# A change to a kernel

A Trainium2 kernel in Tile for eight cores. Each change is traced through the code before it is run; then its result is given, and at the end why.

## The inputs

From the reference program:

~~~python
D_MODEL = 4096
BATCH = 1
SEQ = 256
DEPTH = 1
HEAD_DIM = 128
DILATED_GROUPS = ((128, 1), (512, 4), (2048, 16))
N_GROUPS = len(DILATED_GROUPS)
HEADS_PER_GROUP = D_MODEL // 512
N_HEADS = HEADS_PER_GROUP * N_GROUPS
QKV_WIDTH = N_HEADS * HEAD_DIM
ATTN_WIDTH = HEADS_PER_GROUP * HEAD_DIM
FOURIER_WIDTH = D_MODEL // 2
FOURIER_GROUPS = 8
FOURIER_GROUP_DIM = FOURIER_WIDTH // FOURIER_GROUPS
N_BRANCHES = 2
ROPE_THETA = 10000.0
NORM_EPS = 1e-6
NEG_INF = -1e30
IN_SPLITS = (QKV_WIDTH, QKV_WIDTH, QKV_WIDTH, ATTN_WIDTH, FOURIER_WIDTH, FOURIER_WIDTH, N_BRANCHES * D_MODEL)
IN_WIDTH = sum(IN_SPLITS)
kernel_name = "hybrid_dilated_attn_fnet_gated_block"
_drawn_inputs = setup_float32
def setup_float32(seed: int = 0) -> dict:
    key = jax.random.key(0)
    ks = jax.random.split(key, 9)
    f32 = jnp.float32
    x = jax.random.normal(ks[0], (BATCH, SEQ, D_MODEL), f32)
    norm_gain = 1.0 + 0.02 * jax.random.normal(ks[1], (DEPTH, D_MODEL), f32)
    w_in = jax.random.normal(ks[2], (DEPTH, D_MODEL, IN_WIDTH), f32) * D_MODEL ** -0.5
    gate_bias = 0.01 * jax.random.normal(ks[3], (DEPTH, N_BRANCHES * D_MODEL), f32)
    w_branch_attn = jax.random.normal(ks[4], (DEPTH, ATTN_WIDTH, D_MODEL), f32) * ATTN_WIDTH ** -0.5
    w_branch_fourier = jax.random.normal(ks[5], (DEPTH, FOURIER_WIDTH, D_MODEL), f32) * FOURIER_WIDTH ** -0.5
    w_out = jax.random.normal(ks[6], (DEPTH, D_MODEL, D_MODEL), f32) * D_MODEL ** -0.5
    final_norm_gain = 1.0 + 0.02 * jax.random.normal(ks[7], (D_MODEL,), f32)
    return {"x": x, "norm_gain": norm_gain, "w_in": w_in, "gate_bias": gate_bias,
            "w_branch_attn": w_branch_attn, "w_branch_fourier": w_branch_fourier,
            "w_out": w_out, "final_norm_gain": final_norm_gain}
def setup_float32(seed=0):
    import zlib
    import numpy as np
    out = dict(_drawn_inputs(seed))
    spreads = {}
    factors = {'norm_gain': 8.0, 'gate_bias': 41.931, 'final_norm_gain': 7.981}
    for name, (base, spread) in spreads.items():
        noise = np.random.default_rng([zlib.crc32(name.encode()), seed]).standard_normal(out[name].shape)
        drawn = base * np.exp(spread * noise) if base else spread * noise
        out[name] = __import__('jax').numpy.asarray(drawn.astype(out[name].dtype))
    for name, factor in factors.items():
        out[name] = (out[name] * factor).astype(out[name].dtype)
    return out
def setup_inputs():
    return {k: jnp.asarray(v).astype(jnp.bfloat16) for k, v in setup_float32(0).items()}
~~~

## The kernel

This version passes the check below.

~~~python
import numpy as np
import ml_dtypes
import concourse.bass as bass
from concourse import mybir
from concourse.replica_groups import get_cc_xor_peer_info, get_hbm_peer
BF = mybir.dt.bfloat16
F16 = mybir.dt.float16
F32 = mybir.dt.float32
ALU = mybir.AluOpType
ACTF = mybir.ActivationFunctionType
PSUM = bass.MemoryType.PSUM
P = 128
S = 256
D = 4096
KT = D // P
WSUM = 4
CH = 2
PE = mybir.EngineType.PE
SP = mybir.EngineType.SP
DVE = mybir.EngineType.DVE
ACT = mybir.EngineType.Activation
POOL = mybir.EngineType.Pool
SCALE = 128 ** -0.5
EPS = 1e-6
GROUP = [list(range(8))]
def input_shard_spec():
    every = ("core_a", "core_b", "hbm")
    return {
        "w_branch_attn": (None, None, every),
        "w_branch_fourier": (None, None, every),
        "w_out": (None, None, every),
        "final_norm_gain": (every,),
    }
def _constants():
    pos = np.arange(S, dtype=np.float64)
    inv = 10000.0 ** (-np.arange(64) * 2.0 / 128.0)
    ang = pos[None, :] * inv[:, None]
    cos = np.concatenate([np.cos(ang), np.cos(ang)], 0)
    sin = np.concatenate([-np.sin(ang), np.sin(ang)], 0)
    rope = np.stack([cos, sin], 1)
    f = 2 * np.pi * np.outer(pos, pos) / S
    c, s = np.cos(f), np.sin(f)
    d1 = np.concatenate([c, s], 1) / 16.0
    dft = d1.reshape(2, P, 512).transpose(1, 0, 2)
    d = pos[:, None] - pos[None, :]
    band = np.where(np.abs(d) <= 64, 0.0, -1e30).reshape(2, P, S).transpose(1, 0, 2)
    comb = np.stack([np.where(d[0:P, 0:16] % m == 0, 0.0, -1e30) for m in (4, 16)], 1)
    mask = np.concatenate([band.reshape(P, 512), comb.reshape(P, 32)], 1)
    ident = np.eye(P)
    return {
        "rope": rope.reshape(P, 512).astype(np.float16),
        "dft": dft.reshape(P, 1024).astype(np.float16),
        "mask": mask.astype(ml_dtypes.bfloat16),
        "ident": ident.astype(np.float16),
    }
def kernel(tc, ins, outs):
    nc = tc.nc
    pid = nc.sync.partition_id()
    odd = pid % 2
    pair = pid // 2
    x = ins["x"][0]
    w_in = ins["w_in"][0]
    out = outs[0][0]
    const = {k: nc.inline_tensor(v, name="const_" + k) for k, v in _constants().items()}
    w_a = w_in[:, 0:6144].rearrange("(kt p) (t c) -> p kt t c", p=P, c=1024)
    w_b = w_in[:, 6144:10240].rearrange("(kt p) (t c) -> p kt t c", p=P, c=1024)
    w_uz = w_in[:, 10240:14336].rearrange("(kt p) (t c) -> p kt t c", p=P, c=2048)
    w_g = w_in[:, 14336:22528].rearrange("(kt p) (t c) -> p kt t c", p=P, c=4096)
    def rsqrt(ap):
        nc.scalar.activation(ap, ap, ACTF.Sqrt)
        nc.vector.reciprocal(ap, ap)
    def gather(dst, src):
        with tc.collective(replica_groups=GROUP, shared_outs=[dst], sems=1) as cc:
            cc.remote_dma_broadcast_einops(dst, src, remote_sem=cc.sems[0], repeat="R p f -> S p R f")
            cc.wait_inc(cc.sems[0], 16, acquire=[dst])
    with (
        tc.tile_pool(name="keep", bufs=1) as keep,
        tc.tile_pool(name="gw", bufs=3) as gpool,
        tc.tile_pool(name="work", bufs=2) as work,
        tc.tile_pool(name="ps", bufs=1, space=PSUM) as ps,
        tc.manual_schedule(engines={PE, SP, DVE, ACT}),
    ):
        def bank(b, shape, dtype=F32, name="ps"):
            return ps.tile(shape, dtype, name=f"{name}_b{b}", tag=f"{name}_b{b}", offset=2048 * b)
        gain32 = keep.tile([P, KT], F32, name="gain32")
        xh = keep.tile([P, KT, S], F16, name="xh")
        rope = keep.tile([P, 2, S], F32, name="rope")
        dft = keep.tile([P, 2, 512], F16, name="dft")
        mask = keep.tile([P, 544], BF, name="mask")
        ident = keep.tile([P, P], F16, name="ident")
        gain_rows = keep.tile([KT, P], BF, name="gain_rows")
        gbias = keep.tile([P, 8], BF, name="gbias")
        hbias = keep.tile([P, 8], F32, name="hbias")
        fgain = keep.tile([P, 512], BF, name="fgain")
        xres = keep.tile([P, 2, 512], BF, name="xres")
        ones = keep.tile([P, P], BF, name="ones")
        rstd = keep.tile([P, 512], F32, name="rstd")
        rcol = keep.tile([P, 2], F32, name="rcol")
        rcol4 = keep.tile([P, 2], F32, name="rcol4")
        stage = keep.tile([P, 2, 5, S], F16, name="stage")
        full = keep.tile([P, 10, S], F16, name="full")
        usb = keep.tile([P, 2, S], F16, name="usb")
        silf = keep.tile([P, 512], F32, name="silf")
        sila = keep.tile([P, S], F32, name="sila")
        tg = keep.tile([P, 8, S], F32, name="tg")
        oa = keep.tile([P, S], BF, name="oa")
        yf = keep.tile([P, 512], BF, name="yf")
        oa_all = keep.tile([P, 8, S], BF, name="oa_all")
        yf_all = keep.tile([P, 8, 512], BF, name="yf_all")
        warm = work.tile([P, 512], BF, name="warm", tag="w2", bufs=5)
        xsum = keep.tile([P, 4, KT // 2, P], F16, name="xsum")
        nc.vector.memset(warm[:], 0.0)
        nc.vector.memset(ones[:], 1.0)
        nc.scalar.dma_start(out=gain_rows[:], in_=ins["norm_gain"][0].rearrange("(kt p) -> kt p", p=P))
        nc.scalar.dma_start(out=ident[:], in_=const["ident"][:])
        wp = bank(7, [P, 512], name="warm")
        def warm_up(n):
            for i in range(n):
                nc.tensor.matmul(wp[:], lhsT=warm[:, 0:P], rhs=warm[:], start=True, stop=True)
        warm_up(5)
        gp = bank(6, [P, KT], name="gain")
        nc.tensor.matmul(gp[:], lhsT=gain_rows[:], rhs=ident[0:KT, 0:KT], start=True, stop=True)
        nc.vector.tensor_copy(gain32[:], gp[:])
        warm_up(2)
        gw = []
        def load_gate_unit(u):
            g = gpool.tile([P, KT, S], BF, name="gw", tag="gw")
            gw.append(g)
            for q in range(8):
                nc.sync.dma_start(
                    out=g[:, q * 4:(q + 1) * 4, :],
                    in_=w_b[:, q * 4:(q + 1) * 4, bass.ds(odd * 2 + 1, 1), bass.ds(pair * S, S)].rearrange("p k t c -> p (k t) c") if u == 0
                    else w_g[:, q * 4:(q + 1) * 4, (u - 1) // 2, bass.ds(pid * 512 + (u - 1) % 2 * S, S)],
                )
        with (
            tc.tile_pool(name="w1", bufs=6) as w1pool,
            tc.tile_pool(name="xt", bufs=3) as xtpool,
        ):
            acc = xtpool.tile([P, 1024], F32, name="acc", bufs=1)
            rope16 = xtpool.tile([P, 2, S], F16, name="rope16", bufs=1)
            parts2 = xtpool.tile([P, 2, S], BF, name="parts2", bufs=1)
            pb = [bank(b, [P, 512], name="p1") for b in range(6)]
            ssb = None
            def load_x(c, lo, hi, xt):
                nc.scalar.dma_start(out=xt[:, lo:hi, :], in_=x[:, (c * 4 + lo) * P:(c * 4 + hi) * P], transpose=True)
            def use_x(c, xt):
                for j in range(4):
                    kt = c * 4 + j
                    nc.vector.tensor_scalar(
                        out=xh[:, kt, :], in0=xt[:, j, :], scalar1=gain32[:, kt:kt + 1], scalar2=None, op0=ALU.mult
                    )
                if c >= 4:
                    lo, hi = xh[:, (c - 4) * 4:(c - 3) * 4, :], xh[:, c * 4:(c + 1) * 4, :]
                    sums4 = [xsum[:, i, (c - 4) * 4:(c - 3) * 4, :] for i in range(4)]
                    for i, a, b in (
                        (0, lo[:, :, P:S], lo[:, :, 0:P]), (1, hi[:, :, P:S], sums4[0]),
                        (2, hi[:, :, P:S], lo[:, :, P:S]), (3, hi[:, :, 0:P], sums4[1]),
                    ):
                        nc.vector.tensor_tensor(out=sums4[i], in0=a, in1=b, op=ALU.subtract)
                sq = xtpool.tile([P, 1024], F32, name="sq", bufs=1)
                nc.scalar.activation(sq[:], xt[:].rearrange("p a b -> p (a b)"), ACTF.Square)
                if c == 0:
                    nc.gpsimd.tensor_copy(acc[:], sq[:])
                else:
                    nc.gpsimd.tensor_tensor(out=acc[:], in0=acc[:], in1=sq[:], op=ALU.add)
            xts = {}
            def fetch_x(c):
                xts[c] = xtpool.tile([P, 4, S], BF, name="xt")
                load_x(c, 0, 4, xts[c])
            for c in range(KT // CH):
                if c == 0:
                    xts[0] = xtpool.tile([P, 4, S], BF, name="xt")
                    load_x(0, 0, 2, xts[0])
                    load_x(0, 2, 4, xts[0])
                    use_x(0, xts[0])
                    fetch_x(1)
                elif c % 2 == 1 and c <= 13:
                    use_x((c + 1) // 2, xts[(c + 1) // 2])
                    if c <= 11:
                        fetch_x((c + 3) // 2)
                w1 = w1pool.tile([P, CH, 1536], BF, name="w1")
                for j in range(CH):
                    kt = c * CH + j
                    nc.sync.dma_start(
                        out=w1[:, j, 0:768].rearrange("p (t c) -> p t c", c=S), in_=w_a[:, kt, bass.ds(odd * 3, 3), bass.ds(pair * S, S)]
                    )
                    nc.sync.dma_start(
                        out=w1[:, j, 768:1024].rearrange("p (t c) -> p t c", c=S), in_=w_b[:, kt, bass.ds(odd * 2, 1), bass.ds(pair * S, S)]
                    )
                    nc.sync.dma_start(
                        out=w1[:, j, 1024:1536].rearrange("p (t c) -> p t c", c=S), in_=w_uz[:, kt, :, bass.ds(pid * S, S)]
                    )
                if c == 12:
                    nc.sync.dma_start(out=rope16[:], in_=const["rope"][:].rearrange("p (a b) -> p a b", a=2))
                for j in range(CH):
                    kt = c * CH + j
                    first, last = kt == 0, kt == KT - 1
                    for t in range(10):
                        off = t * P if t < 8 else 1280 + (t - 8) * P
                        b = t // 2
                        nc.tensor.matmul(
                            pb[b][:, (t % 2) * S:(t % 2 + 1) * S], lhsT=w1[:, j, off:off + P], rhs=xh[:, kt, :],
                            start=first and t % 2 == 0, stop=last and t % 2 == 1, skip_group_check=True,
                        )
                    for t in range(2):
                        nc.tensor.matmul(
                            pb[5][:, t * S:(t + 1) * S], lhsT=xh[:, kt, t * P:(t + 1) * P], rhs=w1[:, j, 1024:1280],
                            start=first and t == 0, stop=last and t == 1, skip_group_check=True,
                        )
                    if kt == 28:
                        nc.vector.tensor_tensor(out=acc[:, 0:512], in0=acc[:, 0:512], in1=acc[:, 512:1024], op=ALU.add)
                        nc.vector.tensor_tensor(out=acc[:, 0:256], in0=acc[:, 0:256], in1=acc[:, 256:512], op=ALU.add)
                        ssb = bank(7, [P, 512], name="ss")
                        nc.vector.tensor_copy(parts2[:, 0, :], acc[:, 0:256])
                        nc.vector.tensor_tensor(out=parts2[:, 1, :], in0=acc[:, 0:256], in1=parts2[:, 0, :], op=ALU.subtract)
                        for i in range(2):
                            nc.tensor.matmul(ssb[:, 0:256], lhsT=ones[:], rhs=parts2[:, i, :], start=i == 0, stop=i == 1, skip_group_check=True)
                        for t in range(2):
                            for i in range(2):
                                nc.tensor.matmul(
                                    ssb[:, 256 + t:257 + t], lhsT=parts2[:, i, t * P:(t + 1) * P], rhs=ones[:, 0:1],
                                    start=False, stop=i == 1, skip_group_check=True,
                                )
                        nc.vector.tensor_scalar(out=rstd[:, 0:256], in0=ssb[:, 0:256], scalar1=1.0 / D, scalar2=EPS, op0=ALU.mult, op1=ALU.add)
                        nc.vector.tensor_scalar(out=rcol[:], in0=ssb[:, 256:258], scalar1=1.0 / D, scalar2=EPS, op0=ALU.mult, op1=ALU.add)
                        rsqrt(rstd[:, 0:256])
                        rsqrt(rcol[:])
                        nc.vector.tensor_scalar(out=rcol4[:], in0=rcol[:], scalar1=0.25, scalar2=None, op0=ALU.mult)
                        nc.vector.tensor_copy(rstd[:, 256:512], rstd[:, 0:256])
                        for i in range(2):
                            nc.vector.tensor_tensor(out=rope[:, i, :], in0=rope16[:, i, :], in1=rstd[:, 0:256], op=ALU.mult)
            load_gate_unit(0)
            nc.sync.dma_start(out=dft[:], in_=const["dft"][:].rearrange("p (a b) -> p a b", a=2))
            nc.sync.dma_start(out=mask[:], in_=const["mask"][:])
            for t in range(2):
                nc.sync.dma_start(
                    out=gbias[:, t * 4:(t + 1) * 4],
                    in_=ins["gate_bias"][0].rearrange("(t c) -> t c", t=2)[t, bass.ds(pid * 512, 512)].rearrange("(m p) -> p m", p=P),
                )
            load_gate_unit(1)
        flat = stage[:].rearrange("p t b s -> p (t b s)")
        pt = flat[:, 0:6 * S].rearrange("p (j s) -> p j s", j=6)
        vtok = flat[:, 6 * S:9 * S].rearrange("p (j s) -> p j s", j=6)
        with tc.tile_pool(name="wb", bufs=1) as wb:
            w_bf = wb.tile([P, 16, 512], BF, name="w_bf")
            w_ba = wb.tile([P, 8, 512], BF, name="w_ba")
            w_o = [wb.tile([P, 16, 512], BF, name="w_o0")]
            load_gate_unit(2)
            load_gate_unit(3)
            for t in range(2):
                nc.sync.dma_start(out=xres[:, t, :], in_=x[t * P:(t + 1) * P, bass.ds(pid * 512, 512)])
            nc.sync.dma_start(out=fgain[:], in_=ins["final_norm_gain"][:].partition_broadcast(P))
            load_gate_unit(4)
            w_o.append(gpool.tile([P, 16, 512], BF, name="w_o1", tag="gw"))
            def load(dst, src, c0):
                for c in range(0, dst.shape[1], 2):
                    nc.sync.dma_start(out=dst[:, c:c + 2, :], in_=src.rearrange("(kt p) n -> p kt n", p=P)[:, c0 + c:c0 + c + 2, :])
            load(w_bf, ins["w_branch_fourier"][0], 0)
            load(w_ba, ins["w_branch_attn"][0], 0)
            load(w_o[0], ins["w_out"][0], 0)
            load(w_o[1][:, 0:8, :], ins["w_out"][0], 16)
            nc.vector.tensor_scalar(out=hbias[:], in0=gbias[:], scalar1=0.5, scalar2=None, op0=ALU.mult)
            H = KT // 2
            wsum = {}
            def weight_sum(u, i):
                g = gw[u]
                a11, a12, a21, a22 = g[:, 0:H, 0:P], g[:, H:KT, 0:P], g[:, 0:H, P:S], g[:, H:KT, P:S]
                if i == 3:
                    (nc.vector if u == 0 else nc.gpsimd).tensor_tensor(out=a21, in0=a11, in1=a21, op=ALU.subtract)
                    return
                t = wb.tile([P, H, P], F16, name="wsum", tag="wsum", bufs=WSUM)
                wsum[u, i] = t
                x0, x1, op = (
                    (a21, a22, ALU.add), (wsum.get((u, 0)), a11, ALU.subtract), (a12, wsum.get((u, 1)), ALU.subtract),
                )[i]
                engine = nc.vector
                engine.tensor_tensor(out=t[:], in0=x0[:] if i == 1 else x0, in1=x1[:] if i == 2 else x1, op=op)
            ready = []
            def gate_sums():
                u, px, py = ready.pop(0)
                e = work.tile([P, 4, P], F32, name="e", tag="w2", bufs=5)
                if u == 0:
                    gn = None
                    quarter = [stage[:, i // 2, 4, i % 2 * P:(i % 2 + 1) * P] for i in range(4)]
                else:
                    gn = work.tile([P, 512], F32, name="gn", tag="w2", bufs=5)
                    quarter = [gn[:, i * P:(i + 1) * P] for i in range(4)]
                nc.scalar.copy(e[:, 0, :], px[:, 0, :])
                for o, i0, i1 in (
                    (e[:, 1, :], e[:, 0, :], px[:, 1, :]), (quarter[0], e[:, 0, :], py[:, 0, :]),
                    (e[:, 2, :], e[:, 1, :], px[:, 2, :]), (e[:, 3, :], e[:, 1, :], py[:, 1, :]),
                    (quarter[1], e[:, 2, :], px[:, 3, :]), (quarter[3], e[:, 2, :], py[:, 1, :]),
                    (quarter[2], e[:, 3, :], py[:, 2, :]),
                ):
                    nc.vector.tensor_tensor(out=o, in0=i0, in1=i1, op=ALU.add)
                if u > 0:
                    nc.vector.tensor_tensor(out=gn[:], in0=gn[:], in1=rstd[:], op=ALU.mult)
                return u, gn
            def gate_out(u, gn):
                for m in range(2):
                    mm = 2 * (u - 1) + m
                    nc.scalar.activation(tg[:, mm, :], gn[:, m * S:(m + 1) * S], ACTF.Tanh, bias=hbias[:, mm:mm + 1], scale=0.5)
            def gate_steps():
                for u in range(5):
                    g = gw[u]
                    px = bank((6, 5)[u % 2], [P, 4, P], name=f"g{u}x")
                    py = bank((7, 4)[u % 2], [P, 3, P], name=f"g{u}y")
                    a11, a12, a21, a22 = g[:, 0:H, 0:P], g[:, H:KT, 0:P], g[:, 0:H, P:S], g[:, H:KT, P:S]
                    products = (
                        (px, 0, a11, xh[:, 0:H, 0:P]), (py, 0, a12, xh[:, H:KT, 0:P]), (py, 2, a22, xsum[:, 3]),
                        (px, 2, (u, 0), xsum[:, 0]), (px, 1, (u, 1), xsum[:, 1]), (px, 3, (u, 2), xh[:, H:KT, P:S]),
                        (py, 1, a21, xsum[:, 2]),
                    )
                    for n, (acc_bank, slot, w, xs) in enumerate(products):
                        w = wsum[w][:] if isinstance(w, tuple) else w
                        for kt in range(H):
                            nc.tensor.matmul(
                                acc_bank[:, slot, :], lhsT=w[:, kt, :], rhs=xs[:, kt, :],
                                start=n < 2 and kt == 0, stop=n >= 5 and kt == H - 1, skip_group_check=True,
                            )
                            if n == 6 and kt == H - 1:
                                ready.append((u, px, py))
                            if kt % 4 == 3:
                                yield
            steps = gate_steps()
            def gates(n):
                for _ in range(n):
                    next(steps, None)
            for i in range(4):
                weight_sum(0, i)
            gates(4)
            for t in range(2):
                nc.scalar.activation(usb[:, t, :], pb[5][:, t * S:(t + 1) * S], ACTF.Copy, scale=rcol[:, t:t + 1])
            nc.vector.tensor_tensor(out=silf[:], in0=pb[4][:], in1=rstd[:], op=ALU.mult)
            def two(ap):
                return ap.rearrange("p (a b) -> p a b", a=2)
            for b in range(3):
                sw = work.tile([P, 512], F32, name="sw", tag="w2", bufs=5)
                t1 = work.tile([P, 512], F32, name="t1", tag="w2", bufs=5)
                nc.scalar.copy(sw[0:64, :], pb[b][64:128, :])
                nc.scalar.copy(sw[64:128, :], pb[b][0:64, :])
                nc.vector.tensor_tensor(out=two(t1[:]), in0=two(pb[b][:]), in1=rope[:, 0:1, :].broadcast_to([P, 2, S]), op=ALU.mult)
                nc.gpsimd.tensor_tensor(out=two(sw[:]), in0=two(sw[:]), in1=rope[:, 1:2, :].broadcast_to([P, 2, S]), op=ALU.mult)
                nc.vector.tensor_tensor(out=stage[:, :, b, :], in0=two(t1[:]), in1=two(sw[:]), op=ALU.add)
                if b == 1:
                    weight_sum(1, 0)
                    weight_sum(1, 3)
            nc.scalar.copy(stage[:, :, 3, :], two(pb[3][:]))
            weight_sum(1, 1)
            weight_sum(1, 2)
            gates(24)
            gate_sums()
            with tc.collective(replica_groups=GROUP, shared_outs=[full[:]], sems=1, alternate_barrier_sems=True) as cc:
                for arm in tc.SwitchCoreId([POOL], n=128):
                    me = arm.logical % 2
                    peer = get_hbm_peer(arm.pa)
                    mine = full[:, me * 5:me * 5 + 5, :]
                    cc.remote_dma(
                        mine, stage[:, 1 - me, :, :], remote_sem=cc.sems[0],
                        pid=peer.peer_pid, routing_id=peer.peer_routing_id, dma_engine_mask=peer.peer_dma_mask & 0x00FF,
                    )
                    cc.remote_dma(
                        mine, stage[:, me, :, :], remote_sem=cc.sems[0],
                        pid=arm.pa.pnc, routing_id=arm.pa.rid, dma_engine_mask=0xFF00,
                    )
                cc.wait_inc(cc.sems[0], 16, acquire=[full[:]])
            th = work.tile([P, 512], F32, name="th", tag="w2", bufs=5)
            nc.scalar.activation(th[:], silf[:], ACTF.Tanh, scale=0.5)
            nc.vector.scalar_tensor_tensor(out=silf[:], in0=th[:], scalar=1.0, in1=silf[:], op0=ALU.add, op1=ALU.mult)
            gates(14)
            pq = work.tile([P, 2, S], F16, name="pq", bufs=1)
            for ct in range(2):
                fp = bank((0, 1)[ct], [P, S], name="fp")
                for st in range(2):
                    for k0, k1, d0 in ((0, 129, 0), (129, 256, S + 1)):
                        nc.tensor.matmul(
                            fp[:, k0:k1], lhsT=usb[:, st, ct * P:(ct + 1) * P], rhs=dft[:, st, d0:d0 + k1 - k0],
                            start=st == 0 and k0 == 0, stop=st == 1 and k0 > 0, skip_group_check=True,
                        )
                nc.scalar.activation(pq[:, ct, :], fp[:], ACTF.Copy, scale=0.25)
            weight_sum(2, 0)
            weight_sum(2, 3)
            gates(8)
            yt = bank(2, [P, 2, S], name="yt")
            for c2 in range(2):
                for h, (k0, k1) in enumerate(((0, 129), (129, 256))):
                    for ct in range(2):
                        nc.tensor.matmul(
                            yt[:, c2, k0:k1], lhsT=dft[:, ct, h * S + c2 * P:h * S + (c2 + 1) * P], rhs=pq[:, ct, k0:k1],
                            start=c2 == 0 and h == 0 and ct == 0, stop=c2 == 1 and h == 1 and ct == 1, skip_group_check=True,
                        )
            even = work.tile([P, 2, S], F32, name="even", tag="w2", bufs=5)
            full_y = work.tile([P, 2, S], F32, name="full_y", tag="w2", bufs=5)
            nc.scalar.copy(even[:, :, 0:129], yt[:, :, 0:129])
            nc.scalar.copy(full_y[:, :, 0:129:128], yt[:, :, 0:129:128])
            nc.vector.tensor_tensor(out=full_y[:, :, 1:128], in0=even[:, :, 1:128], in1=yt[:, :, 129:256], op=ALU.subtract)
            nc.vector.tensor_tensor(out=full_y[:, :, 255:128:-1], in0=even[:, :, 1:128], in1=yt[:, :, 129:256], op=ALU.add)
            nc.vector.tensor_tensor(out=yf[:], in0=full_y[:].rearrange("p a b -> p (a b)"), in1=silf[:], op=ALU.mult)
            gather(yf_all[:], yf[:])
            weight_sum(2, 1)
            weight_sum(2, 2)
            gates(8)
            unit1 = gate_sums()
            gates(14)
            gate_out(*unit1)
            vt = bank(3, [P, 6, P], F16, name="vt")
            for g in range(3):
                for t in range(2):
                    nc.tensor.transpose(vt[:, g * 2 + t, :], full[:, (3, 4, 8)[g], t * P:(t + 1) * P], ident[:])
            for t in range(2):
                by_half = [v.rearrange("p (g t) c -> p t g c", t=2)[:, t] for v in (vtok, vt[:])]
                nc.scalar.activation(by_half[0], by_half[1], ACTF.Copy, scale=rcol4[:, t:t + 1])
            scs = []
            for t in range(2):
                if t == 1:
                    gates(3)
                sc = bank((0, 2)[t], [P, 768], name="sc")
                for g in range(3):
                    nc.tensor.matmul(
                        sc[:, g * S:(g + 1) * S], lhsT=full[:, g, t * P:(t + 1) * P], rhs=full[:, 5 + g, :],
                        start=g != 1, stop=g != 0, skip_group_check=True,
                    )
                scs.append(sc)
            pns = []
            for t in range(2):
                sm = work.tile([P, 768], F32, name="sm", tag="w3", bufs=2)
                mx = work.tile([P, 4], F32, name="mx")
                pn = work.tile([P, 768], F16, name="pn")
                nc.vector.tensor_tensor(out=sm[:, 0:S], in0=scs[t][:, 0:S], in1=mask[:, t * S:(t + 1) * S], op=ALU.add)
                nc.vector.tensor_tensor(
                    out=sm[:, S:768].rearrange("p (g a b) -> p g a b", g=2, b=16),
                    in0=scs[t][:, S:768].rearrange("p (g a b) -> p g a b", g=2, b=16),
                    in1=mask[:, 512:544].rearrange("p (g a b) -> p g a b", g=2, a=1).broadcast_to([P, 2, 16, 16]), op=ALU.add,
                )
                if t == 1:
                    nc.vector.reciprocal(pns[0][1][:, 3:4], pns[0][1][:, 2:3])
                    nc.scalar.activation(pns[0][0][:], pns[0][2][:], ACTF.Copy, scale=pns[0][1][:, 3:4])
                nc.vector.reduce_max(mx[:, 0:1], sm[:], axis=mybir.AxisListType.X)
                nc.vector.tensor_scalar(out=mx[:, 1:2], in0=mx[:, 0:1], scalar1=-SCALE, scalar2=None, op0=ALU.mult)
                nc.scalar.activation(sm[:], sm[:], ACTF.Exp, bias=mx[:, 1:2], scale=SCALE, accum_out=mx[:, 2:3])
                pns.append((pn, mx, sm))
            weight_sum(3, 0)
            weight_sum(3, 3)
            nc.vector.reciprocal(mx[:, 3:4], mx[:, 2:3])
            nc.scalar.activation(pn[:], sm[:], ACTF.Copy, scale=mx[:, 3:4])
            weight_sum(3, 1)
            gates(13)
            unit2 = gate_sums()
            weight_sum(3, 2)
            gates(14)
            for t in range(2):
                tr = bank((0, 2)[t], [P, 6, P], F16, name="tr")
                for j in range(6):
                    nc.tensor.transpose(tr[:, j, :], pns[t][0][:, j * P:(j + 1) * P], ident[:])
                nc.scalar.copy(pt[:, :, t * P:(t + 1) * P], tr[:])
                gates(4)
            gate_out(*unit2)
            th2 = work.tile([P, 512], F32, name="th2", tag="w2", bufs=5)
            nc.vector.tensor_tensor(out=th2[:, 256:512], in0=full[:, 9, :], in1=rstd[:, 0:256], op=ALU.mult)
            nc.scalar.activation(th2[:, 0:256], th2[:, 256:512], ACTF.Tanh, scale=0.5)
            nc.vector.scalar_tensor_tensor(out=sila[:], in0=th2[:, 0:256], scalar=1.0, in1=th2[:, 256:512], op0=ALU.add, op1=ALU.mult)
            ot = bank(1, [P, S], name="ot")
            for j in range(6):
                nc.tensor.matmul(ot[:], lhsT=vtok[:, j, :], rhs=pt[:, j, :], start=j == 0, stop=j == 5)
            nc.vector.tensor_tensor(out=oa[:], in0=ot[:], in1=sila[:], op=ALU.mult)
            gather(oa_all[:], oa[:])
            for i in (0, 3, 1, 2):
                weight_sum(4, i)
            gates(8)
            gate_out(*gate_sums())
            gates(4 * KT)
            gate_out(*gate_sums())
            mix_all = gpool.tile([P, 2, 8, 512], BF, name="mix_all", tag="gw")
            for h in range(2):
                hs = slice(h * P, (h + 1) * P)
                pa = bank((3, 0)[h], [P, 4, P], name="pa")
                pf = bank((4, 1)[h], [P, 4, P], name="pf")
                for kt in range(16):
                    for m in range(4):
                        nc.tensor.matmul(
                            pf[:, m, :], lhsT=w_bf[:, kt, m * P:(m + 1) * P],
                            rhs=yf_all[:, kt // 2, (kt % 2) * S + h * P:(kt % 2) * S + (h + 1) * P],
                            start=kt == 0 and m == 0, stop=kt == 15 and m == 3, skip_group_check=True,
                        )
                for kt in range(8):
                    for m in range(4):
                        nc.tensor.matmul(
                            pa[:, m, :], lhsT=w_ba[:, kt, m * P:(m + 1) * P], rhs=oa_all[:, kt, hs],
                            start=kt == 0 and m == 0, stop=kt == 7 and m == 3, skip_group_check=True,
                        )
                m1 = work.tile([P, 4, P], F32, name="m1", tag="w2", bufs=5)
                m2 = work.tile([P, 4, P], F32, name="m2", tag="w2", bufs=5)
                mix = keep.tile([P, 4, P], BF, name=f"mix{h}")
                nc.vector.scalar_tensor_tensor(out=m2[:], in0=tg[:, 0:4, hs], scalar=1.0, in1=pa[:], op0=ALU.add, op1=ALU.mult)
                nc.vector.scalar_tensor_tensor(out=m1[:], in0=tg[:, 4:8, hs], scalar=1.0, in1=pf[:], op0=ALU.add, op1=ALU.mult)
                nc.vector.tensor_tensor(out=mix[:], in0=m1[:], in1=m2[:], op=ALU.add)
                gather(mix_all[:, h], mix[:].rearrange("p a b -> p (a b)"))
                if h == 0:
                    nc.vector.memset(w_o[1][:, 8:16, 0:1], 0.0)
                    load(w_o[1][:, 8:16, :], ins["w_out"][0], 24)
            def project(b, h, c0, c1):
                po = bank(b, [P, c1 - c0], name="po")
                nc.tensor.matmul(po[:], lhsT=ident[:], rhs=xres[:, h, c0:c1], start=True, stop=False)
                for kt in range(KT):
                    nc.tensor.matmul(
                        po[:], lhsT=mix_all[:, h, kt // 4, (kt % 4) * P:(kt % 4 + 1) * P], rhs=w_o[kt // 16][:, kt % 16, c0:c1],
                        start=False, stop=kt == KT - 1,
                    )
                return po
            def columns(po, c0, c1, ss):
                n = c1 - c0
                ys = keep.tile([P, n], BF, name=f"ys{n}")
                jk = work.tile([P, 512], F32, name="jk", tag="w2", bufs=5)
                nc.vector.tensor_tensor(out=ys[:], in0=po[:], in1=fgain[:, c0:c1], op=ALU.mult)
                nc.scalar.activation(jk[:, 0:n], po[:], ACTF.Square, accum_out=ss)
                return ys
            def deliver(parts, y_all, sums):
                k = len(parts)
                ss = keep.tile([P, k], F32, name=f"ss{k}")
                with tc.collective(replica_groups=GROUP, shared_outs=[y_all, sums], sems=1, alternate_barrier_sems=True) as cc:
                    for i, (po, c0, c1) in enumerate(parts):
                        ys = columns(po, c0, c1, ss[:, i:i + 1])
                        for arm in tc.SwitchCoreId([POOL], n=128):
                            rank = arm.logical % 8
                            first = get_cc_xor_peer_info(arm.logical, rank)
                            sends = [(y_all[:, rank, c0:c1], ys[:]), (sums[:, rank * k:(rank + 1) * k], ss[:])]
                            for dst, src in sends[:1 if i < k - 1 else 2]:
                                cc.remote_dma(
                                    dst, src, remote_sem=cc.sems[0],
                                    pid=first.peer_pid, routing_id=first.peer_routing_id, dma_engine_mask=first.peer_dma_mask,
                                )
                            if rank == 0 and i == k - 1:
                                cc.wait_inc(cc.sems[0], (k + 1) * (4 * 16 + 4 * 8), acquire=[y_all, sums])
            def finish(h, sums, y_all):
                tot = keep.tile([P, 2], F32, name=f"tot{h}")
                nc.vector.reduce_sum(tot[:, 0:1], sums, axis=mybir.AxisListType.X)
                nc.scalar.activation(tot[:, 1:2], tot[:, 0:1], ACTF.Sqrt, bias=eps, scale=1.0 / D)
                nc.vector.reciprocal(tot[:, 1:2], tot[:, 1:2])
                for r0, r1 in ((0, 1), (1, 3), (3, 5), (5, 8)):
                    y = y_all[:, r0:r1, :]
                    nc.vector.tensor_scalar(out=y, in0=y, scalar1=tot[:, 1:2], scalar2=None, op0=ALU.mult)
                    nc.sync.dma_start(out=out[h * P:(h + 1) * P, r0 * 512:r1 * 512].rearrange("p (a b) -> p a b", b=512), in_=y)
            rank = nc.partition_id()
            eps = keep.tile([P, 2], F32, name="eps")
            nc.vector.memset(eps[:], EPS)
            nc.scalar.activation(eps[:, 1:2], eps[:, 0:1], ACTF.Sqrt)
            eps = eps[:, 0:1]
            sums = [keep.tile([P, 8 * (h + 1)], F32, name=f"sums{h}") for h in range(2)]
            y_both = gpool.tile([P, 2, 8, 512], BF, name="y_both", tag="gw")
            y_first, y_second = y_both[:, 0], y_both[:, 1]
            deliver([(project(2, 0, 0, 512), 0, 512)], y_first, sums[0][:])
            left = project(5, 1, 0, 320)
            right = project(6, 1, 320, 512)
            with tc.If(rank == 0):
                finish(0, sums[0][:], y_first)
            deliver([(left, 0, 320), (right, 320, 512)], y_second, sums[1][:])
            with tc.If(rank == 0):
                finish(1, sums[1][:], y_second)
~~~

## The check

Each version is built for the chip and then run in the instruction-level simulator with its race detector on. The run must end, and the outputs must be finite and agree with the reference within bounds. A version can fail by a data race, a semaphore race, a deadlock, NaN or inf, wrong values, a read of memory that it has not written, or a refusal by the build. The simulator fills memory that was never written with NaN and refuses most reads of bytes that still belong to an earlier tile. Tile gives a tile its slot at its first write; tiles of one tag take their slots in the order in which the code first writes them, while other ready work may be reordered; a deadlock over slots is found when the kernel is built.

## Change 1, to the kernel above

~~~diff
--- before.py
+++ after.py
@@ -141,8 +141,8 @@
             parts2 = xtpool.tile([P, 2, S], BF, name="parts2", bufs=1)
             pb = [bank(b, [P, 512], name="p1") for b in range(6)]
             ssb = None
-            def load_x(c, lo, hi, xt):
-                nc.scalar.dma_start(out=xt[:, lo:hi, :], in_=x[:, (c * 4 + lo) * P:(c * 4 + hi) * P], transpose=True)
+            def load_x(c, lo, hi, xt, queue=nc.scalar):
+                queue.dma_start(out=xt[:, lo:hi, :], in_=x[:, (c * 4 + lo) * P:(c * 4 + hi) * P], transpose=True)
             def use_x(c, xt):
                 for j in range(4):
                     kt = c * 4 + j
@@ -173,11 +173,13 @@
                     load_x(0, 0, 2, xts[0])
                     load_x(0, 2, 4, xts[0])
                     use_x(0, xts[0])
-                    fetch_x(1)
+                    xts[1] = xtpool.tile([P, 4, S], BF, name="xt")
                 elif c % 2 == 1 and c <= 13:
                     use_x((c + 1) // 2, xts[(c + 1) // 2])
                     if c <= 11:
                         fetch_x((c + 3) // 2)
+                if c == 2:
+                    load_x(1, 0, 2, xts[1], nc.sync)
                 w1 = w1pool.tile([P, CH, 1536], BF, name="w1")
                 for j in range(CH):
                     kt = c * CH + j
@@ -190,6 +192,8 @@
                     nc.sync.dma_start(
                         out=w1[:, j, 1024:1536].rearrange("p (t c) -> p t c", c=S), in_=w_uz[:, kt, :, bass.ds(pid * S, S)]
                     )
+                    if kt == 4:
+                        load_x(1, 2, 4, xts[1], nc.sync)
                 if c == 12:
                     nc.sync.dma_start(out=rope16[:], in_=const["rope"][:].rearrange("p (a b) -> p a b", a=2))
                 for j in range(CH):
@@ -259,7 +263,6 @@
             load(w_ba, ins["w_branch_attn"][0], 0)
             load(w_o[0], ins["w_out"][0], 0)
             load(w_o[1][:, 0:8, :], ins["w_out"][0], 16)
-            nc.vector.tensor_scalar(out=hbias[:], in0=gbias[:], scalar1=0.5, scalar2=None, op0=ALU.mult)
             H = KT // 2
             wsum = {}
             def weight_sum(u, i):
@@ -397,6 +400,7 @@
             nc.vector.tensor_tensor(out=full_y[:, :, 255:128:-1], in0=even[:, :, 1:128], in1=yt[:, :, 129:256], op=ALU.add)
             nc.vector.tensor_tensor(out=yf[:], in0=full_y[:].rearrange("p a b -> p (a b)"), in1=silf[:], op=ALU.mult)
             gather(yf_all[:], yf[:])
+            nc.vector.tensor_scalar(out=hbias[:], in0=gbias[:], scalar1=0.5, scalar2=None, op0=ALU.mult)
             weight_sum(2, 1)
             weight_sum(2, 2)
             gates(8)
~~~

### Trace

1. Hunks in order.
- `load_x` gains `queue=nc.scalar`, so the transposing DMA can issue from either queue.
- At c = 0, `fetch_x(1)` becomes a bare `xts[1] = xtpool.tile(...)`: tag `xt`, 3 slots, [128, 4, 256] BF, 2 KiB per partition.
- At c = 2, `load_x(1, 0, 2, xts[1], nc.sync)` is added ahead of that trip's `w1`.
- At kt == 4, `load_x(1, 2, 4, xts[1], nc.sync)` is added after that trip's `w_uz` DMA.
- The `hbias` product moves from before `weight_sum` to after `gather(yf_all[:], yf[:])`.

2. Indices of the added loads. For c = 1, lo = 0, hi = 2, the source is columns 512 to 768 of `x`, and the destination is `xt[:, 0:2, :]`. For lo = 2, hi = 4, it is columns 768 to 1024 into `xt[:, 2:4, :]`. Together they cover the same 512 columns as the former single load. Shapes match and the dtype is BF. The Trainium skill's DMA page allows a plain DMA transpose from SP or ACT with a 2-byte dtype into SBUF, so the operands are legal.

3. Could two transposing streams collide, now that SP and ACT both transpose? The Trainium skill's DMA page warns that two such streams in flight together corrupt both destinations and must be serialized on the full completion count. The framework serializes transposes across descriptor streams on its own, and these DMAs are ordinary traced instructions outside any critical section. The question closes on that serialization.

4. The `hbias` move. The reader is `gate_out`, through `bias=hbias[:, mm:mm + 1]`. Its first call is `gate_out(*unit1)`, after `gates(8)`, `unit1 = gate_sums()` and `gates(14)`, all traced after the new position. The first `gate_sums()`, for u = 0, has its return dropped and reads no `hbias`. The source `gbias` is loaded in the earlier phase. The write still precedes every read, so this closes.

5. Who writes `xts[1]` before its first read? Running the c loop by hand:
- c = 0: `xts[0]` gets columns 0:2 and 2:4, then `use_x(0, xts[0])`. The name `xts[1]` is bound to a tile, with no write.
- c = 1: `elif c % 2 == 1 and c <= 13` holds; (1 + 1) // 2 = 1, so `use_x(1, xts[1])` is traced. Next `fetch_x(2)` writes `xts[2]`.
- c = 2: an even trip, with no `use_x`. Here come the two SP loads into `xts[1]`, the second at kt = 2·2 + 0 = 4.
- c = 3: `use_x(2, xts[2])`, `fetch_x(3)`.
- c = 13: `use_x(7, xts[7])`, no fetch.

So `xts[1]` is consumed one trip before it is first written.

6. What does `use_x(1, xts[1])` read? For j = 0..3 it runs `nc.vector.tensor_scalar(out=xh[:, kt, :], in0=xt[:, j, :], ...)` with kt = 4..7, and then `nc.scalar.activation(sq[:], xt[:]...)`. All five read the complete tile. No second `use_x(1, ...)` follows at c = 2 or later, so `xh[:, 4:8, :]` is never computed from the loaded data.

7. Could scheduling place the c = 2 loads ahead of those reads? Dependencies are taken from the traced order. The later DMA against the earlier reads is a write-after-read, so the loads come after the reads. DVE, ACT and SP are also in `manual_schedule`. No reorder can turn the later write into the source of the earlier read. A tile has no slot until its first write, so the reads refer to a tile without initialized bytes.

8. Form of the failure. If the reads receive an address, the bytes are unwritten or another tile's. Were NaN allowed through, it would enter `xh`, then all of `pb[0]` to `pb[5]`. A refusal or a slot cycle in the builder is another form. The printed lines do not settle which check speaks first, but the read before any write is certain.

9. Slots otherwise: `xts[0]`, `xts[2]`, `xts[1]` would be first written in that order, filling 3 slots; `xts[3]` then reuses the slot of `xts[0]`, whose readers ran at c = 0. That part alone raises no fault.

10. Weighing: the transpose streams and the `hbias` move close. The read of `xts[1]` at c = 1, before its loads at c = 2, occurs on every schedule and is met early. The expected result is a refusal for a read of memory that was never written, with a builder deadlock as the lesser alternative.

Verdict before the run: it reads memory that it has not written, or goes out of bounds (chance of passing: 2 in 100).

### Result

The version read memory that it had not written, or went out of bounds.

~~~text
concourse.bass_interp.WorkerFailure: Worker process crashed during simulation: 1 (exit code 1), 2 (exit code 1), 3 (exit code 1), 4 (exit code 1), 5 (exit code 1), 6 (exit code 1), 8 (exit code 1)
Worker 1 raised RuntimeError: Attempt to read data for sbuf tensor xt_177 (id: 38) accessed memory that's uninitialized
(The other workers' errors are in this exception's `raised`, and on stderr.)
~~~

## Trying a fix

Step 5 found it: worker 1's uninitialized `xt_177` is, very likely, `xts[1]`, read by `use_x(1, xts[1])` at c = 1, before the loads at c = 2 and kt == 4. Both halves must precede that call; c = 0 and kt == 0 keep them on SP among weights.

~~~diff
--- before.py
+++ after.py
@@ -179,5 +179,5 @@
                     if c <= 11:
                         fetch_x((c + 3) // 2)
-                if c == 2:
+                if c == 0:
                     load_x(1, 0, 2, xts[1], nc.sync)
                 w1 = w1pool.tile([P, CH, 1536], BF, name="w1")
@@ -193,5 +193,5 @@
                         out=w1[:, j, 1024:1536].rearrange("p (t c) -> p t c", c=S), in_=w_uz[:, kt, :, bass.ds(pid * S, S)]
                     )
-                    if kt == 4:
+                    if kt == 0:
                         load_x(1, 2, 4, xts[1], nc.sync)
                 if c == 12:
~~~

Both half loads now come in trip c = 0, so the tile is fully written before its five reads at c = 1. First writes run `xts[0]`, `xts[1]`, `xts[2]` over three slots, as before the change. What remains new is the alternation of transposes between ACT and SP, which Tile serializes, and the later `hbias` write, still ahead of `gate_out`. A second fault hidden by the first is unlikely. Chance of passing: 93 in 100.

The patched version passed the check.

The run confirms that with both halves loaded at c = 0 the read fault is gone and no second fault was hidden; the patched version was not run on a chip. The patch cures the fault. It gives up the later placement at c = 2. "among weights" is false for the first half: it is issued before every `w1` load, and only the second follows the three weight DMAs of kt = 0.

## Why change 1 failed

The rule, a tile's write has to stand before its read in traced order, comes from the code and the message: Tile takes dependencies from that order, so a later write cannot feed an earlier read. Before the change, `fetch_x(1)` at c = 0 protected these lines. A chip would be harmed: `xh[:, 4:8, :]` would be computed from stale SBUF bytes and never recomputed.

The trace in hindsight. The forecast was right. Step 5 decided it. Step 6 is false in "All five read the complete tile": each of the four `tensor_scalar` instructions reads one slice, `xt[:, j, :]`, and only the `Square` activation reads the whole tile; the fault is the same, since no slice was written. Step 9 holds: `fetch_x(3)` is at c = 3, after the c = 2 loads, so the order of first writes is as stated. The result settles step 8's open doubt: the build went through, with no slot deadlock, and the simulator refused an uninitialized read. Step 3's closing on transposes from two queues is supported by the patched version, which keeps both SP loads; no chip run shows it.

To carry over. When a tile's load is moved to a later loop trip, run the loop's index arithmetic for its consumer as well, and check that the load is still traced before every read: in an earlier trip, or above the read in the same trip.
